# A change to a kernel

A Trainium2 kernel in raw Bass. Each change is traced through the code before it is run; then its result is given, and at the end why.

## The inputs

From the reference program:

~~~python
D_MODEL = 1024
BATCH = 1
SEQ = 256
DEPTH = 2
N_META = 16
D_ATTN = D_MODEL // 2
D_RNN = D_MODEL - D_ATTN
N_HEADS = 8
QK_NOPE = 64
QK_ROPE = 32
QK_HEAD = QK_NOPE + QK_ROPE
V_HEAD = D_ATTN // N_HEADS
Q_LORA = 384
KV_LORA = 256
ROPE_BASE = 10000.0
N_RNN_BLOCKS = 8
RNN_BLOCK = D_RNN // N_RNN_BLOCKS
CONV_W = 4
LRU_C = 8.0
D_FF = 2816
N_EXPERTS = 8
TOP_K = 2
D_FF_EXPERT = 1408
Q_BLOCK = 128
EPS = 1e-6
N_DENSE = (DEPTH + 1) // 2
N_MOE = DEPTH // 2
SPLITS = (Q_LORA, Q_LORA + KV_LORA, Q_LORA + KV_LORA + QK_ROPE, Q_LORA + KV_LORA + QK_ROPE + D_RNN)
D_IN = Q_LORA + KV_LORA + QK_ROPE + 2 * D_RNN
kernel_name = "hymba_mla_rglru_moe_trunk"
~~~

The reference program's inputs, by name, type and shape:

~~~text
x: float32 [1, 256, 1024]
positions: int32 [1, 256]
meta_tokens: float32 [16, 1024]
norm_mix_g: float32 [2, 1024]
w_in: float32 [2, 1024, 1696]
q_norm_g: float32 [2, 384]
w_uq: float32 [2, 384, 768]
kv_norm_g: float32 [2, 256]
w_ukv: float32 [2, 256, 1024]
q_head_g: float32 [2, 96]
k_head_g: float32 [2, 96]
conv_w: float32 [2, 4, 512]
conv_b: float32 [2, 512]
w_a: float32 [2, 8, 64, 64]
b_a: float32 [2, 512]
w_i: float32 [2, 8, 64, 64]
b_i: float32 [2, 512]
lru_lambda: float32 [2, 512]
attn_out_g: float32 [2, 512]
rnn_out_g: float32 [2, 512]
w_out: float32 [2, 1024, 1024]
norm_ffn_g: float32 [2, 1024]
ffn_w_gate: float32 [1, 1024, 2816]
ffn_w_up: float32 [1, 1024, 2816]
ffn_w_down: float32 [1, 2816, 1024]
router_w: float32 [1, 1024, 8]
moe_w_gate: float32 [1, 8, 1024, 1408]
moe_w_up: float32 [1, 8, 1024, 1408]
moe_w_down: float32 [1, 8, 1408, 1024]
~~~

## The kernel

This version passes the check below. Parts that the changes do not touch are left out, as marked.

~~~python
import concourse.bass as bass
from concourse import mybir
from concourse.alu_op_type import AluOpType as ALU
from contextlib import ExitStack, contextmanager
import numpy as np
F32 = mybir.dt.float32
F32R = mybir.dt.float32r
I32 = mybir.dt.int32
U32 = mybir.dt.uint32
ACT = mybir.ActivationFunctionType
AX = mybir.AxisListType
P = 128
D = 1024
KD = D // P
SEQ, NMETA = 256, 16
T = SEQ + NMETA
DEPTH = 2
DH2 = D // 2
CH = DH2 // P
NH, NOPE, ROPE = 8, 64, 32
QKH = NOPE + ROPE
# ... lines 22 to 28 left out
NE, FE = 8, 1408
FEC = FE // P
EPS = 1e-6
TILES = [(0, NMETA), (NMETA, P), (NMETA + P, P)]
RAW = 4
SLOT = 3072
SPL = 4
PIECE = 1536
GC = 256
HALF_A = 6 * P
HALF_B = FE - HALF_A
C_ID, C_LT = 0, P
# ... lines 41 to 52 left out
C_ALL = C_LAST + 2
# ... lines 54 to 76 left out
ROWS = {}
# ... lines 78 to 81 left out
    ROWS[_name] = (_n, _k)
    _n += DEPTH * _k
NROWS = _n
def columns(inputs):
    c = np.zeros((P, P), np.float32)
    for name, (first, per) in ROWS.items():
        a = inputs["q_head_g" if name == "q_rope_g" else name]
        if name == "q_rope_g":
            c[:, first:first + DEPTH] = np.tile(a[:, NOPE:QKH], (1, P // ROPE)).T
# ... lines 91 to 102 left out
class Block:
    def __init__(self, bank, order, before, per_order=0, per_before=0):
        self.bank, self.order, self.before = bank, order, before
        self.per_order, self.per_before = per_order, per_before
    def ready(self, i=0):
        return self.order + 1 + self.per_order * i
    def emptied(self, i=0):
# ... lines 110 to 112 left out
        self.order, self.before, self.blocks, self.turn = 0, [0] * 8, {}, 0
    def add(self, name, bank=None):
        if bank is None:
            bank, self.turn = self.turn % 4, self.turn + 1
        self.blocks[name] = Block(bank, self.order, self.before[bank])
        self.order += 1
        self.before[bank] += 1
# ... lines 120 to 128 left out
        self.eng, self.sem, self.base, self.n = eng, sem, 0, 0
    def link(self, ins):
        ins.then_inc(self.sem, 1)
        self.n += 1
        self.eng.wait_ge(self.sem, self.base + self.n)
# ... lines 134 to 165 left out
def plan_blocks():
    pl = Plan()
    for l in range(DEPTH):
        def add(*name, bank=None):
            pl.add((l, *name), bank)
# ... lines 171 to 221 left out
        for m in range(KD):
            add("wo", m, bank=None if l == 0 else (0, 1, 2, 7, 0, 1, 2, 0)[m])
            if l and m == 4:
                pl.add(("ut", 0, 0), 4)
                pl.add(("ut", 1, 0), 6)
        if l == 0:
            for j, b in enumerate((0, 1, 2, 3)):
                pl.add(("ff0", j), b)
# ... lines 230 to 243 stand in the diff
W0 = SPL
PAIRS = NE // 2
XB, XH = (3, 2), (2, 2)
TURN_A, TURN_B = ((1, 4, 1), (0, 2, 2)), ((1, 4, 2), (0, 1, 3))
META = NH
# ... lines 249 to 255 left out
POWERS, _k = {}, 0
# ... lines 257 to 259 left out
        POWERS[_l, _name] = _k
# ... lines 261 to 265 left out
def build(nc, ins, out):
    pl = plan_blocks()
    B = pl.blocks
    positions = ins["positions"]
    with ExitStack() as ctx:
        def sem(name):
            return ctx.enter_context(nc.semaphore(name))
        def sb(name, shape, dt=F32, to=ctx):
            return to.enter_context(nc.sbuf_tensor(name, shape, dt))
        ps = ctx.enter_context(nc.psum_tensor("ps", [P, 8, 512], F32))
# ... lines 276 to 278 left out
        con = sb("con", [P, C_ALL])
        vec = sb("vec", [P, P])
        hT = sb("hT", [P, KD, T])
        u32 = sb("u32", [P, KD, T])
        other = ExitStack()
        side = sb("side", [P, 4, DH2], to=other)
        other.close()
        uhi = sb("uhi", [P, KD, T], F32R)
        ulo = sb("ulo", [P, KD, T], F32R)
        one = sb("one", [P, 1])
# ... lines 289 to 295 left out
        rv = sb("rv", [P, 5])
# ... lines 297 to 308 left out
        rw = sb("rw", [P, KD, NE])
# ... lines 310 to 316 left out
        qT = sb("qT", [P, NH, T], to=mixer)
# ... lines 318 to 348 left out
        moe = ExitStack()
        acc = sb("acc", [P, 2, D], to=moe)
        sel = sb("sel", [P, 2, NE + 1], to=moe)
        gate = sb("gate", [P, 2, NE + 1], to=moe)
        pos = sb("pos", [P, 2, NE + 1], to=moe)
        lgt = sb("lgt", [P, 2, NE], to=moe)
        pick = sb("pick", [P, 2, 2, NE], to=moe)
        top = sb("top", [P, 2, 8], to=moe)
        topi = sb("topi", [P, 2, 8], U32, to=moe)
        topf = sb("topf", [P, 2, 8], to=moe)
        rtmp = sb("rtmp", [P, 6, NE], to=moe)
# ... lines 360 to 368 stand in the diff
        sg = sb("sg", [P, HALF_A], to=moe)
        act1 = sb("act1", [P, HALF_A], to=moe)
        hact = sb("hact", [P, FE], to=moe)
        heh = sb("heh", [P, FEC, P], F32R, to=moe)
        hel = sb("hel", [P, FEC, P], F32R, to=moe)
        ysb = sb("ysb", [P, 2, D], to=moe)
        moe.close()
# ... lines 376 to 378 left out
        w_used = sem("w_used")
        filled = sem("filled")
        emptied = [sem(f"emptied{b}") for b in range(8)]
        x_in = [sem(f"x{n}_in") for n in range(2)]
        first_in = [sem(f"first{n}_in") for n in range(2)]
# ... lines 384 to 386 left out
        rw_in = sem("rw_in")
# ... lines 388 to 393 left out
        h_done = sem("h_done")
        nsq_done = sem("nsq_done")
        uhi_done = sem("uhi_done")
        ulo_done = sem("ulo_done")
        u_done = sem("u_done")
# ... lines 399 to 401 left out
        var_done = sem("var_done")
        rstd_done = sem("rstd_done")
# ... lines 404 to 447 left out
        top_done = sem("top_done")
        topx = sem("topx")
        nsum_done = sem("nsum_done")
        sel_done = sem("sel_done")
        flag_done = sem("flag_done")
        tok_hi = sem("tok_hi")
        tok_lo = sem("tok_lo")
# ... lines 455 to 459 left out
        xr_free = [sem(f"x{b}_free") for b in range(2)]
        sg_done = sem("sg_done")
# ... lines 462 to 467 stand in the diff
        d_link = sem("d_link")
        p_link = sem("p_link")
        a_link = sem("a_link")
        block = ctx.enter_context(nc.Block())
        ident = con[:, C_ID:C_ID + P]
        def col(name, l, k=0, rows=slice(0, P)):
            first, per = ROWS[name]
            n = first + l * per + k
            return vec[rows, n:n + 1]
        def fill(eng, b, i=0):
            if b.before or b.per_before:
                if isinstance(b.emptied(i), int) and b.emptied(i) == 0:
                    return
                eng.wait_ge(emptied[b.bank], b.emptied(i))
        def bank(b, rows=slice(0, P), cols=slice(0, T)):
# ... lines 483 to 537 left out
        def _(sp):
# ... lines 539 to 543 left out
            def mixer_loads(l):
                pieces = {0: 3, 1: 6, 2: 8, 3: 10, 6: 12, 7: 14, 8: 16, 9: 18, 10: 20, 11: 22}
                for j in range(PER_MIX):
# ... lines 547 to 563 left out
                    if not l and not j:
                        for m in range(QC):
# ... lines 566 to 568 left out
                            if m == 0:
                                half = slice(KD // 2, KD)
# ... lines 571 to 764 left out
        def _(act):
# ... lines 766 to 791 left out
            def take(b, dst, func=ACT.Copy, rows=slice(0, P), cols=slice(0, T), done=None, i=0, **kw):
                act.wait_ge(filled, b.ready(i))
                act.activation(dst, bank(b, rows, cols), func, **kw).then_inc(emptied[b.bank], 1)
            def chunk(phase, c, c0, split_it=True):
                act.wait_ge(h_done, KD * phase + c + 1)
                l, g = divmod(phase, 2)
                if split_it:
                    act.activation(uhi[:, c, c0:T], hT[:, c, c0:T], ACT.Copy,
                                   scale=col(("norm_mix_g", "norm_ffn_g")[g], l, c)).then_inc(uhi_done, 1)
                dst = u32 if split_it else qT
                act.activation(dst[:, c, c0:T], hT[:, c, c0:T], ACT.Square).then_inc(nsq_done, 1)
            def root_all(b, dst, n, done):
                act.wait_ge(filled, b.ready())
                act.activation(dst, bank(b), ACT.Sqrt, bias=eps[:, :], scale=1.0 / n).then_inc(emptied[b.bank], 1)
                act.wait_ge(emptied[b.bank], b.before + 1)
                mark().then_inc(done, 1)
            def root_rows(b, rows):
                act.wait_ge(filled, b.ready())
                act.activation(rr[0:rows, :], bank(b, slice(0, rows)), ACT.Sqrt, bias=eps[0:rows, :])\
                    .then_inc(emptied[b.bank], 1)
                act.wait_ge(emptied[b.bank], b.before + 1)
                mark().then_inc(rows_root, 1)
            def first_high(c):
                act.wait_ge(x_in[c // (KD // 2)], 16)
                act.activation(uhi[:, c, :], hT[:, c, :], ACT.Copy, scale=col("norm_mix_g", 0, c)).then_inc(uhi_done, 1)
            def first_squares(cs):
                for c in cs:
                    act.activation(u32[:, c, :], hT[:, c, :], ACT.Square).then_inc(nsq_done, 1)
            def tables():
# ... lines 821 to 825 left out
                act.activation(spt[:, 1, :], spt[:, 0, :], ACT.Exp, scale=-1.0).then_inc(splus_e, 1)
            def w(e, p, *js):
# ... lines 828 to 833 stand in the diff
            mix(0, 0)
            for c in range(KD // 2, KD):
# ... lines 836 to 841 left out
            for l in range(DEPTH):
# ... lines 843 to 849 left out
                for k, (name, c) in enumerate(IN_BLOCKS[:N_IN - CH]):
                    if (name, c) == ("xr", 1):
                        root_rows(B[l, "latss"], 2 * ROPE)
                    if name == "xr" and c == 0:
                        act.wait_ge(cq_raw, 6 * l + 6)
                        act.activation(u32[:, 0:QC, :], cq[:, :, :], ACT.Square).then_inc(squares, 1)
# ... lines 856 to 930 left out
                def exponential(t, h):
                    lead, n = TILES[t]
# ... lines 933 to 941 left out
                def out_high(t):
                    lead, n = TILES[t]
                    b = B[l, "ot", t]
                    act.wait_ge(filled, b.ready())
                    for c in range(CH):
                        act.activation(mx[:, 0, c, lead:lead + n], ps[:, b.bank, c * P:c * P + n], ACT.Copy,
                                       scale=col("attn_out_g", l, c)).then_inc(mixhi, 1)
# ... lines 949 to 1004 left out
                for t in tl:
                    if t == 2:
                        take(B[l, "rnbc"], rr[:, c0:T], cols=slice(c0, T))
                    out_high(t)
                for m in range(KD):
                    if m < SPL:
                        mix(l, N_IN + SPL + m)
                    if m >= SPL and l == 0:
# ... lines 1013 to 1018 stand in the diff
                    act.wait_ge(n2_filled, 1)
                    act.activation(rsb[:, :], ps[:, 4, 0:T], ACT.Sqrt, bias=eps[:, :], scale=1.0 / D).then_inc(n2_root, 1)
                    def tanh_gate(k):
                        act.wait_ge(gs_done, k)
                        act.activation(tff[:, :, :], gsf[:, :, :], ACT.Tanh, scale=0.5).then_inc(sgff, 1)
                    with act.Fori(0, 5) as i:
                        for g in range(2):
# ... lines 1026 to 1032 left out
                            act.activation(ahi[:, bass.ds(4 * i + 2 * g, 2), :], aff[:, :, :], ACT.Copy).then_inc(ahi_done, 1)
# ... lines 1034 to 1039 left out
                    act.activation(ahi[:, 20:22, :], aff[:, :, :], ACT.Copy).then_inc(ahi_done, 1)
                    for m in range(KD):
                        if m < KD - 2:
# ... lines 1043 to 1054 stand in the diff
                def tokens(low, i):
                    for b in range(4):
                        act.wait_ge(xg_full, 8 * PAIRS * p + 4 * low + b + 1 + 8 * i)
                        act.activation((xel if low else xeh)[:, 2 * b:2 * b + 2, :, :],
                                       ps[:, b, :].rearrange("p (k h n) -> p k h n", k=2, h=2), ACT.Copy).then_inc(xg_free, 1)
                def result(e, side, early=False):
                    act.wait_ge(w_used, W0 + EP * (e + e0 + 1))
                    act.wait_ge(slot_done, e + e0 + 1)
# ... lines 1063 to 1076 stand in the diff
                            act.activation(heh[:, k0:k0 + cnt, :], ps[:, 6 + bk, 0:cnt * P].rearrange("p (k n) -> p k n", k=cnt),
                                           ACT.Copy).then_inc(xr_hi[bk], 1)
                            k0 += cnt
                    if not first:
# ... lines 1081 to 1092 stand in the diff
                    turned(0, TURN_A)
                    w(e, p, 16, 17, 18)
                    if gathers is not None:
                        act.wait_ge(w_used, used + 16)
# ... lines 1097 to 1103 left out
                    if more:
                        w(e + 1, p, 0, 1, 2)
# ... lines 1106 to 1111 stand in the diff
                with act.Fori(0, PAIRS - 2) as i:
                    expert(2 * i + 2, 0, None, True)
# ... lines 1114 to 1126 left out
        def _(dve):
# ... lines 1128 to 1149 left out
            def w(e, p, *js):
                for j in js:
                    land, piece = expert_piece(j)
                    lo(MOES0 + j + EP * NE * p, land + PER_EXPERT * NE * p, piece, e, PER_EXPERT)
# ... lines 1154 to 1171 left out
            for l in range(DEPTH):
# ... lines 1173 to 1249 left out
                for h in range(0, NH, 2):
# ... lines 1251 to 1256 left out
                    two = slice(b.bank, b.bank + 2)
# ... lines 1258 to 1268 left out
                def maxima(t):
                    lead, n = TILES[t]
# ... lines 1271 to 1284 left out
                def turned(t, h):
                    b = B[l, "p", t, h]
                    cols = t * P if h < META else TILES[t][1]
# ... lines 1288 to 1312 left out
                def out_low(t):
                    lead, n = TILES[t]
# ... lines 1315 to 1385 left out
                if l == 0:
                    out_low(0)
# ... lines 1388 to 1393 stand in the diff
                    b = B[l, "wo", m]
                    dve.wait_ge(filled, b.ready())
                    dve.tensor_tensor(rsb[:, c0:T], bank(b, cols=slice(c0, T)), rr[:, c0:T], ALU.mult)\
                       .then_inc(emptied[b.bank], 1)
                    dve.wait_ge(emptied[b.bank], b.before + 1)
                    dve.tensor_tensor(hT[:, m, c0:T], hT[:, m, c0:T], rsb[:, c0:T], ALU.add).then_inc(h_done, 1)
                    dve.wait_ge(h_done, KD * (2 * l + 1) + m + 1)
                    if l:
                        dve.tensor_scalar(u32[:, m, c0:T], hT[:, m, c0:T], col("norm_ffn_g", l, m), None, ALU.mult)\
                           .then_inc(u_done, 1)
                    if m < SPL:
# ... lines 1405 to 1412 stand in the diff
                    dve.wait_ge(n2_root, 1)
                    dve.reciprocal(rsb[:, :], rsb[:, :]).then_inc(rsb_done, 1)
                    def group(banks, k, gate_at, m, lows):
# ... lines 1416 to 1419 left out
                        dve.engine_nop().then_inc(gs_done, 1)
# ... lines 1421 to 1429 left out
                        dve.engine_nop().then_inc(aff_done, 1)
                        dve.wait_ge(ahi_done, k + 1)
                        dve.tensor_tensor(alo[:, bass.ds(m, 2), :], aff[:, :, :], ahi[:, bass.ds(m, 2), :].bitcast(F32),
                                          ALU.subtract).then_inc(alo_done, 1)
# ... lines 1434 to 1445 left out
                    for m in range(KD):
                        i, q = divmod(m, 4)
                        b = B["dn", q]
                        dve.wait_ge(filled, b.ready(i))
                        link(dve.tensor_tensor(gsf[:, m % 2, :], bank(b), rsb[:, :], ALU.mult))
                        dve.engine_nop().then_inc(emptied[b.bank], 1)
                        dve.tensor_tensor(hT[:, m, :], hT[:, m, :], gsf[:, m % 2, :], ALU.add).then_inc(h_done, 1)
                        dve.wait_ge(h_done, 2 * KD + m + 1)
# ... lines 1454 to 1460 left out
            def hot(i, p):
                for t in range(2):
                    for half in range(2):
                        e = 2 * i + half
                        q = dve.tensor_scalar(onehot[:, t, half, :], con[:, C_IOTA + P * p:C_IOTA + P * p + P],
                                              pos[:, t, bass.ds(e, 1)], None, ALU.is_equal)
# ... lines 1467 to 1477 stand in the diff
               .then_inc(emptied[b.bank], 1)
            dve.wait_ge(emptied[b.bank], b.before + 1)
# ... lines 1480 to 1486 left out
            e8 = con[:, C_E8:C_E8 + NE].rearrange("p (a b e) -> p a b e", a=1, b=1).to_broadcast([P, 2, 2, NE])
            chosen = topf[:, :, 0:2].rearrange("p t (j o) -> p t j o", o=1).to_broadcast([P, 2, 2, NE])
            link(dve.tensor_tensor(pick[:, :, :, :], e8, chosen, ALU.is_equal))
            dve.tensor_tensor(sel[:, :, 0:NE], pick[:, :, 0, :], pick[:, :, 1, :], ALU.add).then_inc(sel_done, 1)
# ... lines 1491 to 1512 stand in the diff
            link(dve.tensor_reduce(rtmp[:, 4, 0:1], rtmp[:, 5, :], AX.X, ALU.max))
            dve.tensor_scalar(flag[:, :], rtmp[:, 4, 0:1], float(P), None, ALU.is_gt).then_inc(flag_done, 1)
# ... lines 1515 to 1520 stand in the diff
                link(dve.reciprocal(rtmp[:, 2, 0:2], rtmp[:, 2, 0:2]))
                link(dve.tensor_tensor(rtmp[:, 3, 0:2], rtmp[:, 2, 0:2], rtmp[:, 1, 0:2], ALU.mult))
                def share(j):
                    return rtmp[:, 2 + j, 0:2].rearrange("p (t o) -> p t o", o=1).to_broadcast([P, 2, NE])
                dve.tensor_tensor(pick[:, :, 0, :], pick[:, :, 0, :], share(0), ALU.mult)
                link(dve.tensor_tensor(pick[:, :, 1, :], pick[:, :, 1, :], share(1), ALU.mult))
                link(dve.tensor_tensor(gate[:, :, 1:NE + 1], pick[:, :, 0, :], pick[:, :, 1, :], ALU.add))
                def column(j):
# ... lines 1529 to 1535 stand in the diff
                for t in range(2):
                    for hf in range(2):
                        b = B["ht", t, hf]
                        dve.wait_ge(emptied[b.bank], b.before + 1)
                for bk in range(2):
                    dve.engine_nop().then_inc(xr_free[bk], 1)
            def experts(p):
                e0 = NE * p
                base = [XB[b] * NE * p for b in range(2)]
                hbase = [XH[b] * NE * p for b in range(2)]
                def slots(e, side, full):
# ... lines 1547 to 1553 stand in the diff
                    n0 = [base[bk] + XB[bk] * e for bk in range(2)]
                    used = W0 + EP * (e + e0)
                    two = "p (b n) -> p b n"
                    def turned(k0, bks, k):
                        for bk, cnt, blk in bks:
                            dve.wait_ge(xr_hi[bk], hbase[bk] + k + XH[bk] * e)
                            dve.tensor_tensor(hel[:, k0:k0 + cnt, :], ps[:, 6 + bk, 0:cnt * P].rearrange("p (k n) -> p k n", k=cnt),
                                              heh[:, k0:k0 + cnt, :].bitcast(F32), ALU.subtract).then_inc(xr_free[bk], 1)
                            k0 += cnt
                    def silu(hf, width):
                        dve.wait_ge(sg_done, 2 * (e + e0) + hf + 1)
                        dve.scalar_tensor_tensor(act1[:, 0:2 * width].rearrange(two, b=2), sg[:, 0:2 * width].rearrange(two, b=2),
                                                 1.0, ps[:, 0:2, 0:width], ALU.add, ALU.mult).then_inc(gate_read, 1)
# ... lines 1567 to 1583 stand in the diff
                    w(e, p, 12, 13, 14)
                    silu(1, HALF_B // 2)
# ... lines 1586 to 1613 left out
        def _(pe):
# ... lines 1615 to 1643 left out
            for l in range(DEPTH):
# ... lines 1645 to 1725 left out
                def value_block(t):
                    lead, m = TILES[t]
# ... lines 1728 to 1745 left out
                for part in range(4):
                    for g in range(NH // 2):
# ... lines 1748 to 1751 left out
                        q = pe.matmul(ps[ROPE * g:ROPE * (g + 1), b.bank, 0:T], w, sq, start=(part == 0), stop=(part == 3),
                                      skip_group_check=True)
# ... lines 1754 to 1777 left out
                def score(t):
                    lead, n = TILES[t]
# ... lines 1780 to 1788 left out
                def variance():
# ... lines 1790 to 1792 left out
                    for t in tiles(l):
                        lead, n = TILES[t]
# ... lines 1795 to 1798 left out
                def values(t, p_too=True, o_too=True):
                    lead, n = TILES[t]
# ... lines 1801 to 1803 left out
                    for i in range(len(its) + AHEAD):
# ... lines 1805 to 1821 left out
                        if o_too and i >= AHEAD:
# ... lines 1823 to 1825 left out
                            if g == META:
                                pe.wait_ge(v0_done, l + 1)
                                pe.matmul(ps[0:n, o, :], pT[:, META % 3, 0:n], vt[:, 0, :], start=(t == 0), stop=True,
                                          skip_group_check=True).then_inc(filled, 1)
                            else:
                                for j in range(t):
                                    q = pe.matmul(ps[0:n, o, g * VH:(g + 1) * VH], pT[:, g % 3, j * P:(j + 1) * P],
                                                  vt[:, j + 1, g * VH:(g + 1) * VH], start=(g == 0 and j == 0), stop=False,
                                                  skip_group_check=True)
# ... lines 1835 to 1854 left out
                def scale_spread():
                    b = B[l, "rnbc"]
                    fill(pe, b)
                    pe.wait_ge(rn_power, 2 * (l + 1))
                    for t in tiles(l):
                        lead, n = TILES[t]
                        q = pe.matmul(ps[:, b.bank, lead:lead + n], rnr[0:n, t:t + 1].to_broadcast([n, P]), ident[0:n, 0:n],
                                      start=True, stop=True)
                    q.then_inc(filled, 1)
                halves = range(4)
                def chosen(c):
# ... lines 1866 to 1879 stand in the diff
                        if c % 4 == 0:
                            fill(pe, b)
# ... lines 1882 to 1900 stand in the diff
                    fill(pe, b)
                    dense_block(b, SPLIT0[l] + N_IN + m, range(CH, KD), P, c0, mix_in, stop=False)
# ... lines 1903 to 1910 left out
                for m in range(KD):
                    b = B[l, "wo", m]
                    if m not in halves:
# ... lines 1914 to 1925 stand in the diff
                        for m in range(4):
                            chunk_ready(s + m, i, per)
                            pe.wait_ge(emptied[banks[m]], emp[m])
                            for kk in range(KD):
# ... lines 1930 to 1933 left out
                                q = matmul3(pe, ps[:, banks[m], 0:T], (whi[:, sl, at:at + P], wlo[:, sl, at:at + P]),
                                            (uhi[:, kk, :], ulo[:, kk, :]), kk == 0, kk == KD - 1)
                            q.then_inc(filled, 1)
                            if not per and m == 0:
                                pe.wait_ge(emptied[4], B["ff", 0].before)
                                pe.wait_ge(nsq_done, 2 * KD)
                                total(4, u32, KD).then_inc(n2_filled, 1)
# ... lines 1941 to 1956 left out
                    for m in range(KD):
                        i, q = divmod(m, 4)
                        if m >= 2:
                            b = B["dn", q]
# ... lines 1961 to 1971 stand in the diff
            before = con[:, C_LT:C_LT + P]
            every = one[:, :].to_broadcast([P, P])
# ... lines 1974 to 1990 stand in the diff
                e0 = NE * p
                base = [XB[b] * NE * p for b in range(2)]
                def room(bk, k):
                    pe.wait_ge(xr_free[bk], k + 1)
                def gather(part, banks):
                    for b in banks:
                        for c in range(2):
                            at = (2 * b + c) * P
                            for t in range(2):
                                m = pe.matmul(ps[:, b, c * 2 * P:(c + 1) * 2 * P], part[:, t * D + at:t * D + at + P],
                                              onehot[:, t, :, :], start=(t == 0), stop=(t == 1))
                        m.then_inc(xg_full, 1)
                def gather_low(i):
                    for b in range(4):
                        pe.wait_ge(xg_free, 8 * PAIRS * p + b + 1 + 8 * i)
                        if isinstance(i, int) and not i and not p:
                            pe.wait_ge(tok_lo, 1 + b // 2)
                        gather(tokl, (b,))
                def expert(e, half, pair, gathers, first=False):
                    n0 = [base[b] + XB[b] * e for b in range(2)]
# ... lines 2011 to 2013 left out
                    def hidden(hf, kind, width, js):
                        for c in js:
                            sl = weights(8 * hf + 4 * kind + c)
                            if c == 0:
                                pe.wait_ge((gate_read, hact_done)[kind], 2 * (e + e0) + hf + 1)
                            if not half and not hf and not kind:
                                pe.wait_ge(xg_free, 8 * PAIRS * p + (6, 6, 7, 8)[c] + 8 * pair)
                            for k in range(2):
                                kk = 2 * c + k
                                for xs, ws in ((xeh, (whi, wlo)), (xel, (whi,))):
                                    for w in ws:
                                        for n in range(2):
                                            at = k * 2 * width + n * width
                                            q = pe.matmul(ps[:, 2 * kind + n, 0:width], xs[:, kk, half, :],
                                                          w[:, sl, at:at + width],
                                                          start=(kk == 0 and xs is xeh and w is whi),
                                                          stop=(kk == KD - 1 and xs is xel), skip_group_check=True)
                            q.then_inc(w_used, 1)
# ... lines 2032 to 2039 left out
                    def down(*js):
                        for j in js:
                            sl = weights(j)
                            c, n = divmod(j - 16, 2)
                            for k in range(2 if c == 3 else 3):
                                kk = 3 * c + k
                                for xs, w in ((heh, whi), (heh, wlo), (hel, whi)):
                                    at = k * 512
                                    q = pe.matmul(ps[:, 4 + n, :], xs[:, kk, :], w[:, sl, at:at + 512],
# ... lines 2049 to 2065 stand in the diff
                    hidden(1, 1, HALF_B // 2, range(4))
                    if gathers is not None:
                        pe.wait_ge(hot_done, PAIRS * p + 1 + gathers)
                        pe.wait_ge(gate_read, 2 * (e + e0) + 3)
                        gather(tokh, (0, 1))
                    pe.wait_ge(xr_free[1], n0[1] + 2)
                    pe.wait_ge(xr_free[0], n0[0] + 3)
                    if p or not first:
                        pe.wait_ge(y_done, e + e0)
                    down(16)
                    pe.wait_ge(hact_done, 2 * (e + e0) + 3)
# ... lines 2077 to 2083 left out
                    pe.wait_ge(xr_free[1], n0[1] + 3)
                    pe.wait_ge(xr_free[0], n0[0] + 4)
# ... lines 2086 to 2128 left out
~~~

## The check

Each version is built for the chip and then run in the instruction-level simulator with its race detector on. The run must end, and the outputs must be finite and agree with the reference within bounds. A version can fail by a data race, a semaphore race, a deadlock, NaN or inf, wrong values, a read of memory that it has not written, or a refusal by the build. The simulator fills memory that was never written with NaN and refuses most reads of bytes that still belong to an earlier tile.

## Change 1, to the kernel above

~~~diff
--- before.py
+++ after.py
@@ -230,14 +230,15 @@
             pl.loop("ff", [4, 5, 6, 7, 0, 1, 2, 3], 5)
             pl.loop("dn", [4, 5, 6, 7], 2)
         else:
-            add("n2ss", bank=2)
             pl.add("lg", 3)
             pl.add(("ut", 0, 1), 5)
             pl.add(("ut", 1, 1), 7)
+            for t in range(2):
+                pl.add(("ht", t, 0), 4 + 2 * t)
             pl.add("cum", 3)
+            add("n2ss", bank=2)
             for t in range(2):
-                for hf in range(2):
-                    pl.add(("ht", t, hf), 4 + 2 * t + hf)
+                pl.add(("ht", t, 1), 5 + 2 * t)
     return pl
 PER_EXPERT = 12
 EP = 2 * PER_EXPERT
@@ -360,9 +361,9 @@
         flag = sb("flag", [P, 1], I32, to=moe)
         onehot = sb("onehot", [P, 2, 2, P], F32R, to=moe)
         wtok = sb("wtok", [P, 2, NE], to=moe)
-        gcol = sb("gcol", [P, 2, NE, 4], F32R, to=moe)
-        gsel = sb("gsel", [P, 2, 2, 4], F32R, to=moe)
-        slotg = sb("slotg", [P, 2], to=moe)
+        gcol = sb("gcol", [P, 2, NE, 6], F32R, to=moe)
+        gsel = sb("gsel", [P, 2, 2, 6], F32R, to=moe)
+        slotg = sb("slotg", [P, 2, 3], to=moe)
         sloti = sb("sloti", [P, 2], I32, to=moe)
         xeh = sb("xeh", [P, KD, 2, P], F32R, to=moe)
         xel = sb("xel", [P, KD, 2, P], F32R, to=moe)
@@ -462,6 +463,7 @@
         gate_read = sem("gate_read")
         hact_done = sem("hact_done")
         gates_done = sem("gates_done")
+        rwg_done = sem("rwg_done")
         slot_done = sem("slot_done")
         y_done = sem("y_done")
         scattered = sem("scattered")
@@ -828,6 +830,12 @@
                 for j in js:
                     land, piece = expert_piece(j)
                     split(MOES0 + j + EP * NE * p, land + PER_EXPERT * NE * p, piece, e, PER_EXPERT)
+            def tokens_high(hf):
+                for t in range(2):
+                    b = B["ut", t, hf]
+                    act.wait_ge(filled, b.ready())
+                    v = slice(t * D + hf * 512, t * D + hf * 512 + 512)
+                    act.activation(uhi[:, :, :].rearrange("p k t -> p (k t)")[:, v], ps[:, b.bank, :], ACT.Copy)                       .then_inc(tok_hi, 1)
             act.wait_ge(vec_in, 16)
             for c in range(KD // 2):
                 first_high(c)
@@ -1013,6 +1021,8 @@
                         ff(m - SPL)
                     if SPL <= m < KD - 1 and l == 1:
                         w(0, 0, m - SPL)
+                    if m == KD - 2 and l == 1:
+                        tokens_high(0)
                     chunk(2 * l + 1, m, c0, split_it=l == 0)
                 if l == 0:
                     mark(ACT.Sqrt)
@@ -1043,12 +1053,10 @@
                             ff(48 + 2 * m)
                             ff(49 + 2 * m)
                             chunk(2, m, 0)
+            tokens_high(1)
             for hf in range(2):
                 for t in range(2):
-                    act.wait_ge(filled, B["ut", t, hf].ready())
-                    act.wait_ge(rstd_done, POWERS[1, "n2"])
-                    act.activation(uhi[:, :, :].rearrange("p k t -> p (k t)")[:, t * D + hf * 512:t * D + hf * 512 + 512],
-                                   ps[:, B["ut", t, hf].bank, :], ACT.Copy, scale=rv[:, t + 3:t + 4]).then_inc(tok_hi, 1)
+                    take(B["ht", t, hf], acc[:, t, hf * 512:hf * 512 + 512], cols=slice(0, 512))
             def experts(p):
                 e0 = NE * p
                 base = [XB[b] * NE * p for b in range(2)]
@@ -1063,14 +1071,15 @@
                     if p or not early:
                         act.wait_ge(scattered, 16 * (e + e0 - 1))
                     act.activation(ysb[:, side, :], ps[:, 4:6, :].rearrange("p b n -> p (b n)"), ACT.Copy,
-                                   scale=slotg[:, side:side + 1]).then_inc(y_done, 1)
+                                   scale=slotg[:, side, 0:1]).then_inc(y_done, 1)
                 def expert(e, half, gathers, more, first=False):
                     n0 = [base[bk] + XB[bk] * e for bk in range(2)]
                     used = W0 + EP * (e + e0)
                     def sigmoid(hf, width):
                         act.wait_ge(w_used, used + 8 * hf + 4)
+                        act.wait_ge(slot_done, e + e0 + 1)
                         act.activation(sg[:, 0:2 * width].rearrange("p (b n) -> p b n", b=2), ps[:, 0:2, 0:width],
-                                       ACT.Tanh, scale=0.5).then_inc(sg_done, 1)
+                                       ACT.Tanh, scale=slotg[:, half, 1:2]).then_inc(sg_done, 1)
                     def turned(k0, bks):
                         for bk, cnt, blk in bks:
                             act.wait_ge(xr_full[bk], n0[bk] + blk)
@@ -1081,12 +1090,6 @@
                         result(e - 1, 1 - half, early=isinstance(e, int) and e < 3)
                     w(e, p, 3, 4, 5, 6)
                     sigmoid(0, HALF_A // 2)
-                    if first and not p:
-                        act.wait_ge(top_done, 1)
-                        act.activation(rtmp[:, 1, 0:2], rtmp[:, 0, 0:2], ACT.Exp).then_inc(topx, 1)
-                        for t in range(2):
-                            for hf in range(2):
-                                take(B["ht", t, hf], acc[:, t, hf * 512:hf * 512 + 512], cols=slice(0, 512))
                     w(e, p, 7, 8, 9, 10, 11, 12, 13, 14)
                     sigmoid(1, HALF_B // 2)
                     w(e, p, 15)
@@ -1106,6 +1109,9 @@
                 if p:
                     w(0, p, 0, 1, 2)
                 tokens(False, 0)
+                if not p:
+                    act.wait_ge(top_done, 1)
+                    act.activation(rtmp[:, 1, 0:2], rtmp[:, 0, 0:2], ACT.Exp).then_inc(topx, 1)
                 tokens(True, 0)
                 expert(0, 0, None, True, True)
                 expert(1, 1, 1, True)
@@ -1388,6 +1394,19 @@
                 out_low(1)
                 out_low(2)
                 dve.engine_nop().then_inc(mixlo, 1)
+                if l:
+                    g0 = ROWS["norm_ffn_g"][0] + l * KD
+                    dve.wait_ge(rw_in, 16)
+                    dve.tensor_tensor(rw[:, :, :], rw[:, :, :], vec[:, g0:g0 + KD].rearrange("p (k o) -> p k o", o=1)
+                                      .to_broadcast([P, KD, NE]), ALU.mult).then_inc(rwg_done, 1)
+                def tokens_low(t, hf):
+                    b = B["ut", t, hf]
+                    dve.wait_ge(tok_hi, 2 * hf + t + 1)
+                    v = slice(t * D + hf * 512, t * D + hf * 512 + 512)
+                    dve.tensor_tensor(ulo[:, :, :].rearrange("p k t -> p (k t)")[:, v], ps[:, b.bank, :],
+                                      uhi[:, :, :].rearrange("p k t -> p (k t)")[:, v].bitcast(F32), ALU.subtract)                       .then_inc(emptied[b.bank], 1)
+                    if t:
+                        dve.engine_nop().then_inc(tok_lo, 1)
                 b = B[l, "rnbc"]
                 dve.wait_ge(emptied[b.bank], b.before + 1)
                 for m in range(KD):
@@ -1405,8 +1424,11 @@
                         mix(l, N_IN + SPL + m)
                     elif l == 0:
                         ff(m - SPL)
-                    elif m < KD - 1:
+                    elif m < KD - 2:
                         w(0, 0, m - SPL)
+                    elif m == KD - 2:
+                        tokens_low(0, 0)
+                        tokens_low(1, 0)
                     if l == 0:
                         low_chunk(1, m, c0)
                 if l == 0:
@@ -1467,11 +1489,6 @@
                 q.then_inc(hot_done, 1)
             def hot_gates(i):
                 dve.tensor_copy(gsel[:, :, :, :], gcol[:, :, bass.ds(2 * i, 2), :])
-            dve.wait_ge(w_used, W0)
-            b = B[1, "n2ss"]
-            dve.wait_ge(filled, b.ready())
-            dve.tensor_scalar(rv[:, 3:5], ps[:, b.bank, 0:2], 1.0 / D, EPS, ALU.mult, ALU.add).then_inc(var_done, 1)
-            dve.engine_nop().then_inc(emptied[b.bank], 1)
             b = B["lg"]
             dve.wait_ge(filled, b.ready())
             dve.tensor_copy(lgt[:, :, :], ps[:, b.bank, 0:2 * NE].rearrange("p (t e) -> p t e", t=2))\
@@ -1491,22 +1508,18 @@
             dve.wait_ge(sel_done, 1)
             last = con[:, C_LAST:C_LAST + 2].rearrange("p (t o) -> p t o", o=1).to_broadcast([P, 2, NE])
             link(dve.scalar_tensor_tensor(wtok[:, :, :], sel[:, :, 0:NE], 1.0, last, ALU.subtract, ALU.mult))
+            tokens_low(0, 1)
             b = B["cum"]
             dve.wait_ge(filled, b.ready())
             link(dve.tensor_tensor(pos[:, :, 0:NE], ps[:, b.bank, 0:2 * NE].rearrange("p (t e) -> p t e", t=2),
                                    wtok[:, :, :], ALU.add))
             dve.engine_nop().then_inc(emptied[b.bank], 1)
             hot(0, 0)
-            for hf in range(2):
-                for t in range(2):
-                    b = B["ut", t, hf]
-                    dve.wait_ge(tok_hi, 2 * hf + t + 1)
-                    v = slice(t * D + hf * 512, t * D + hf * 512 + 512)
-                    dve.scalar_tensor_tensor(ulo[:, :, :].rearrange("p k t -> p (k t)")[:, v], ps[:, b.bank, :],
-                                             rv[:, t + 3:t + 4], uhi[:, :, :].rearrange("p k t -> p (k t)")[:, v].bitcast(F32),
-                                             ALU.mult, ALU.subtract)\
-                       .then_inc(emptied[b.bank], 1)
-                dve.engine_nop().then_inc(tok_lo, 1)
+            b = B[1, "n2ss"]
+            dve.wait_ge(filled, b.ready())
+            dve.tensor_scalar(rv[:, 3:5], ps[:, b.bank, 0:2], 1.0 / D, EPS, ALU.mult, ALU.add).then_inc(var_done, 1)
+            dve.engine_nop().then_inc(emptied[b.bank], 1)
+            tokens_low(1, 1)
             dve.engine_nop().then_inc(hact_done, 1)
             dve.engine_nop().then_inc(gate_read, 1)
             link(dve.tensor_tensor(rtmp[:, 5, :], pos[:, 0, 0:NE], sel[:, 0, 0:NE], ALU.add))
@@ -1515,6 +1528,7 @@
             link(dve.tensor_tensor(rtmp[:, 0, 0:2], top[:, :, 1], top[:, :, 0], ALU.subtract))
             dve.wait_ge(rstd_done, POWERS[1, "n2"])
             dve.tensor_tensor(rtmp[:, 0, 0:2], rtmp[:, 0, 0:2], rv[:, 3:5], ALU.mult).then_inc(top_done, 1)
+            w(0, 0, 2)
             def shares():
                 dve.wait_ge(topx, 1)
                 link(dve.tensor_scalar(rtmp[:, 2, 0:2], rtmp[:, 1, 0:2], 1.0, None, ALU.add))
@@ -1529,7 +1543,11 @@
                     return gcol[:, :, :, j:j + 1].rearrange("p t e o -> p t (e o)")
                 token = con[:, C_TOK:C_TOK + 2].rearrange("p (t o) -> p t o", o=1).to_broadcast([P, 2, NE])
                 dve.tensor_copy(column(0), token)
-                dve.tensor_scalar(column(3), token, 0.0, None, ALU.mult)
+                dve.tensor_scalar(column(5), token, 0.0, None, ALU.mult)
+                link(dve.tensor_scalar(rtmp[:, 4, 0:2], rv[:, 3:5], 0.5, None, ALU.mult))
+                half_scale = rtmp[:, 4, 0:2].rearrange("p (t o) -> p t o", o=1).to_broadcast([P, 2, NE])
+                link(dve.tensor_copy(column(3), half_scale))
+                dve.tensor_tensor(column(4), half_scale, column(3).bitcast(F32), ALU.subtract)
                 link(dve.tensor_copy(column(1), gate[:, :, 1:NE + 1]))
                 link(dve.tensor_tensor(column(2), gate[:, :, 1:NE + 1], column(1).bitcast(F32), ALU.subtract))
                 dve.tensor_copy(gsel[:, :, :, :], gcol[:, :, 0:2, :]).then_inc(gates_done, 1)
@@ -1547,7 +1565,10 @@
                     dve.wait_ge(xr_full[0], full)
                     if p or not isinstance(e, int) or e >= 2:
                         dve.wait_ge(scattered, 16 * (e + e0 - 1))
-                    dve.tensor_reduce(slotg[:, side:side + 1], ps[:, 6, 1:3], AX.X, ALU.add)
+                    two = ps[:, 6, 1:5].rearrange("p (a b) -> p a b", a=2)
+                    link(dve.tensor_reduce(slotg[:, side, 0:2], two, AX.X, ALU.add))
+                    half_scale = slotg[:, side, 1:2]
+                    dve.scalar_tensor_tensor(slotg[:, side, 2:3], half_scale, 2.0, half_scale, ALU.mult, ALU.mult)
                     dve.tensor_copy(sloti[:, side:side + 1], ps[:, 6, 0:1]).then_inc(slot_done, 1)
                     dve.engine_nop().then_inc(xr_free[0], 1)
                 def expert(e, half, hot_next, more, first=False):
@@ -1567,17 +1588,18 @@
                     def times_up(hf, width):
                         dve.wait_ge(w_used, used + 8 * hf + 8)
                         dve.wait_ge(gate_read, 2 * (e + e0) + hf + 2)
-                        half = slice(HALF_A * hf, HALF_A * hf + 2 * width)
-                        dve.scalar_tensor_tensor(hact[:, half].rearrange(two, b=2), act1[:, 0:2 * width].rearrange(two, b=2), 0.5,
-                                                 ps[:, 2:4, 0:width], ALU.mult, ALU.mult).then_inc(hact_done, 1)
-                    w(e, p, 3, 4, 5, 6)
-                    silu(0, HALF_A // 2)
+                        cols = slice(HALF_A * hf, HALF_A * hf + 2 * width)
+                        dve.scalar_tensor_tensor(hact[:, cols].rearrange(two, b=2), act1[:, 0:2 * width].rearrange(two, b=2),
+                                                 slotg[:, half, 2:3], ps[:, 2:4, 0:width], ALU.mult, ALU.mult)                           .then_inc(hact_done, 1)
                     if first and not p:
                         shares()
+                    w(e, p, 3, 4)
+                    slots(e, half, n0[0] + 1)
+                    w(e, p, 5, 6)
+                    silu(0, HALF_A // 2)
                     w(e, p, 7, 8, 9, 10)
                     times_up(0, HALF_A // 2)
                     w(e, p, 11)
-                    slots(e, half, n0[0] + 1)
                     if hot_next is not None:
                         hot_gates(hot_next)
                         hot(hot_next, p)
@@ -1866,14 +1888,15 @@
                     b = B["lg"]
                     if c == 0:
                         fill(pe, b)
-                        pe.wait_ge(rw_in, 16)
-                    pe.wait_ge(u_done, c + 1)
+                        pe.wait_ge(rwg_done, 1)
+                    pe.wait_ge(h_done, KD * (2 * l + 1) + c + 1)
                     for t in range(2):
                         lead, n = TILES[t + 1]
-                        q = pe.matmul(ps[:, b.bank, t * NE:(t + 1) * NE], u32[:, c, lead:lead + n], rw[:, c, :],
+                        q = pe.matmul(ps[:, b.bank, t * NE:(t + 1) * NE], hT[:, c, lead:lead + n], rw[:, c, :],
                                       start=(c == 0 and t == 0), stop=(c == KD - 1), skip_group_check=True)
                     if c == KD - 1:
                         q.then_inc(filled, 1)
+                    pe.wait_ge(u_done, c + 1)
                     for t in range(2):
                         b = B["ut", t, c // 4]
                         lead, n = TILES[t + 1]
@@ -1882,19 +1905,6 @@
                         q = pe.transpose(ps[:, b.bank, c % 4 * P:c % 4 * P + P], u32[:, c, lead:lead + n], ident)
                         if c % 4 == 3:
                             q.then_inc(filled, 1)
-                def squares_of(c):
-                    b = B[l, "n2ss"]
-                    if c == 0:
-                        fill(pe, b)
-                        pe.matmul(ps[0:1, b.bank, 511:512], one[:, :], one[:, :], start=True, stop=True).then_inc(w_used, W0)
-                        pe.wait_ge(nsum_done, KD - 2)
-                    else:
-                        pe.wait_ge(nsq_done, 4 * KD)
-                    for t in range(2):
-                        lead, n = TILES[t + 1]
-                        q = pe.matmul(ps[:, b.bank, t:t + 1], qT[:, c, lead:lead + n], one[:, :], start=(c == 0 and t == 0),
-                                      stop=(c == KD - 1), skip_group_check=True)
-                    return q
                 pe.wait_ge(rnlo, l + 1)
                 for m in halves:
                     b = B[l, "wo", m]
@@ -1914,12 +1924,9 @@
                         fill(pe, b)
                     dense_block(b, SPLIT0[l] + N_IN + m, range(CH) if m in halves else range(KD), P, c0, mix_in,
                                 start=m not in halves).then_inc(filled, 1)
-                    if l and m == KD - 1:
-                        squares_of(0)
                     if l and m:
                         chosen(m - 1)
                 if l == 1:
-                    squares_of(KD - 1).then_inc(filled, 1)
                     chosen(KD - 1)
                 else:
                     def group(banks, s, per, i, emp):
@@ -1961,11 +1968,15 @@
                             pe.wait_ge(emptied[b.bank], b.emptied(i))
                             down(m, 0)
                         down(m, 1).then_inc(filled, 1)
-            def unused(times):
-                for _ in range(times):
-                    pe.matmul(ps[:, 1, 0:T], ident, con[:, 0:T], start=True, stop=True)
-            pe.wait_ge(emptied[1], pl.before[1])
-            unused(2)
+            def hidden_state(t, hf):
+                lead, n = TILES[t + 1]
+                b = B["ht", t, hf]
+                fill(pe, b)
+                for c in range(4):
+                    q = pe.transpose(ps[:, b.bank, c * P:(c + 1) * P], hT[:, 4 * hf + c, lead:lead + n], ident)
+                q.then_inc(filled, 1)
+            hidden_state(0, 0)
+            hidden_state(1, 0)
             b = B["cum"]
             fill(pe, b)
             pe.wait_ge(sel_done, 1)
@@ -1974,17 +1985,20 @@
             pe.matmul(ps[:, b.bank, 0:2 * NE], before, sel[:, :, 0:NE], start=True, stop=False, skip_group_check=True)
             pe.matmul(ps[:, b.bank, 0:NE], every, sel[:, 1, 0:NE], start=False, stop=True, skip_group_check=True)\
               .then_inc(filled, 1)
-            unused(3)
             tokh = uhi[:, :, :].rearrange("p k t -> p (k t)")
             tokl = ulo[:, :, :].rearrange("p k t -> p (k t)")
-            def hidden_state(t):
+            b = B[1, "n2ss"]
+            fill(pe, b)
+            pe.matmul(ps[0:1, b.bank, 511:512], one[:, :], one[:, :], start=True, stop=True).then_inc(w_used, W0)
+            pe.wait_ge(nsum_done, KD - 2)
+            pe.wait_ge(nsq_done, 4 * KD)
+            for t in range(2):
                 lead, n = TILES[t + 1]
-                for hf in range(2):
-                    b = B["ht", t, hf]
-                    fill(pe, b)
-                    for c in range(4):
-                        q = pe.transpose(ps[:, b.bank, c * P:(c + 1) * P], hT[:, 4 * hf + c, lead:lead + n], ident)
-                    q.then_inc(filled, 1)
+                for c in (0, KD - 1):
+                    q = pe.matmul(ps[:, b.bank, t:t + 1], qT[:, c, lead:lead + n], one[:, :], start=(c == 0), stop=(c == KD - 1))
+            q.then_inc(filled, 1)
+            hidden_state(0, 1)
+            hidden_state(1, 1)
             for b in range(4):
                 pe.wait_ge(emptied[b], pl.before[b])
             def experts(p):
@@ -2049,17 +2063,15 @@
                                                   start=(kk == 0 and xs is heh and w is whi),
                                                   stop=(kk == FEC - 1 and xs is hel), skip_group_check=True)
                             q.then_inc(w_used, 1)
-                    hidden(0, 0, HALF_A // 2, range(4))
-                    if first and not p:
-                        hidden_state(0)
-                        hidden_state(1)
-                    hidden(0, 1, HALF_A // 2, range(4))
+                    hidden(0, 0, HALF_A // 2, range(3))
                     room(0, n0[0])
                     if first and not p:
                         pe.wait_ge(gates_done, 1)
                     for t in range(2):
-                        q = pe.matmul(ps[:, 6, 0:4], onehot[:, t, half, :], gsel[:, t, half, :], start=(t == 0), stop=(t == 1))
+                        q = pe.matmul(ps[:, 6, 0:6], onehot[:, t, half, :], gsel[:, t, half, :], start=(t == 0), stop=(t == 1))
                     q.then_inc(xr_full[0], 1)
+                    hidden(0, 0, HALF_A // 2, (3,))
+                    hidden(0, 1, HALF_A // 2, range(4))
                     hidden(1, 0, HALF_B // 2, range(4))
                     pe.wait_ge(hact_done, 2 * (e + e0) + 2)
                     turn(0, TURN_A)
~~~

### Trace

1. Diff in order.
- Plan: bank sequence becomes lg 3, ut01 5, ut11 7, ht00 4, ht10 6, cum 3, n2ss 2, ht01 5, ht11 7.
- `gcol`/`gsel` go from 4 to 6 columns, `slotg` becomes [P,2,3], and `rwg_done` is new.
- ACT: `tokens_high(0)` at m=6 and `tokens_high(1)` after the loop, without scale. The four `take(B["ht"...], acc...)` move from expert 0 to directly after them. The result scale is `slotg[...,0:1]`, the tanh scale is `slotg[...,1:2]` with a `slot_done` wait, and Exp moves between the two `tokens` calls.
- DVE: `rw` is multiplied by g in place; `tokens_low` is split; the waits on `w_used >= W0` and n2ss ahead of `lgt` go, and n2ss is read after `hot(0, 0)`. `w(0,0,2)` comes later; `shares` and `slots` come earlier.
- PE: the router reads `hT`; `squares_of` becomes a block after cum; `unused` goes; `hidden_state` is halved; the slot matmul has 6 columns and sits after three pieces.

2. Does PE fill in plan order? `chosen(3)` at m=4 gives ut00 and ut10. `chosen(7)` gives lg, ut01, ut11. Then come hidden (0,0) and (1,0), cum, n2ss, hidden (0,1) and (1,1). This equals the plan, so each `filled` value names its own block.

3. Early bank 4/6 use. `fill` for ht00 waits for the `emptied[4]` increment of `tokens_low(0, 0)`. DVE waits `tok_hi >= 1` for bank 4 and 2 for bank 6, so ACT and DVE never share a bank there. ACT's `tokens_high(0)` at m=6 needs only ut00/ut10, which need `h_done`/`u_done` of chunk 3. No cycle arises.

4. Router. `rw` times `vec[:, g0:g0+KD]` is [P,8,8] against [P,8,1] broadcast; h·(g·rw) equals (h·g)·rw. PE waits `rwg_done` once and `h_done` 24+c+1. The rw load's issue place is left out, so DVE's earlier `rw_in` wait cannot be closed completely.

5. Arithmetic. With s = r/2, tanh(s·g') is right. `act1` = (1+tanh)·g'. The factor `slotg[...,2]` = s·2·s = r²/2, giving r·g'·(1+tanh)/2 · r·u' = silu(r·g')·(r·u'). Columns are 0 token, 1-2 gate, 3-4 half scale, 5 zero; `ps[:, 6, 1:5]` as a=2, b=2 sums (1,2) and (3,4). Correct. All six columns are written before `gsel`: column 4 is followed by linked operations on the same queue.

6. n2ss flags. t=0: c=0 start, c=7 accumulate; t=1: c=0 start. The second start clears the bank's written bits, not data, and column 0 is already complete. This agrees with what the Trainium skill's PSUM page states about `first_mm`. Values hold.

7. Slot timing. First expert: `hidden(0,0,range(3))` needs pieces 0-2, and DVE has done `w(0,0,2)`. `gates_done` comes from `shares`, which waits `topx`; ACT issues that after `tokens(False,0)`. Piece 3 then needs DVE `w(3,4)`, placed before `slots`. ACT's `slot_done` wait is met. For e >= 2 the `scattered` wait still guards `slotg[side]`. `times_up` reads column 2 after `silu`, whose `sg_done` passed ACT's `slot_done` wait. The new `link` inside `slots` also runs inside the counted loop; how the link base advances there is left out, so that stays unresolved.

8. Removed waits: what did DVE's n2ss wait protect besides the PSUM bank? The squares for layer 1 lie in `qT`: `dst = u32 if split_it else qT`. `qT` is allocated `to=mixer`, shape [P,8,272], 8704 bytes. `acc`, 8192 bytes, is the first tensor on the `moe` stack. `moe` is entered after the mixer tensors and closed for reuse, just like `other`. Before, `lgt`, `pick`, `sel` and `onehot` were written only after `filled` reached n2ss, thus after PE had read `qT`; `acc` was written inside expert 0. Every moe write shown was behind the last `qT` read.

9. New order. PE: ht00 and ht10 filled, cum (waits `sel_done`), then `pe.wait_ge(nsum_done, KD - 2)` and reads of `qT[:, 0]` and `qT[:, 7]`. ACT: `tokens_high(1)`, then `take(B["ht", 0, 0], acc[:, 0, 0:512])`, which waits only for `filled` of ht00, before n2ss in the plan. Nothing orders that write after the `qT` reads, nor after the folding counted by `nsum_done`. DVE writes `lgt`, `pick`, `sel` and `onehot` before n2ss as well.

10. Do the bytes coincide? If mixer and moe start at one base and `qT` is first there, `qT[:,0]` is bytes 0-1087, inside `acc[:,0,0:512]` (0-2047), and `qT[:,7]` is 7616-8703, inside the end of `acc` and the small router tensors. If a tensor such as a 3264-byte one comes first, `qT[:,0]` is still inside `acc`. Only a `qT` beyond about 8 KiB escapes `acc`. The mixer opening and closing lines are left out, so the overlap is likely, not shown.

11. Would it deadlock? PE's cum needs `sel_done`; DVE reaches it with lg only. `tokens_low(0,1)` needs ACT's `tokens_high(1)`, already possible. n2ss needs `nsum_done`, which depends on ACT's squares, issued before. No cycle.

12. Remaining: `w_used` still gains W0 once before experts. Space growth is about 200 bytes. Scalar operands are legal [P,1] SBUF columns.

13. Weighing: arithmetic, plan order and slot handshake close. The open fault is the loss of order between the last `qT` reads and the first moe writes (`acc` by ACT, `lgt`/`pick`/`onehot` by DVE). With shared bytes it is a write against a read by another engine that no semaphore orders, and it would be met before the experts. The forecast is a data race, with moderate confidence because the allocation base is unseen.

Verdict before the run: it fails with a data race (chance of passing: 40 in 100).

### Result

The version failed with a data race.

~~~text
RaceCondition: Single-core race (core 0)
READ(slotg) without proper synchronization with prior op WRITE(slotg) which is DVE instruction #861, but this READ is only synchronized with DVE instructions through #858.
Prior Instruction I-4429 : DVE TensorReduce wait:S[scattered]>=R[DVE_tmp_4426] out=[dt.float32@slotg_set:[[6, 128], [1, 2]]] in=[dt.float32@ps_set+3073:[[4096, 128], [2, 2], [1, 2]]] op=AluOpType.add axis=AxisListType.X  update:S[d_link]++1
Current Instruction I-4431 : DVE TensorScalarPtr wait:S[d_link]>=97 out=[dt.float32@slotg_set+2:[[6, 128], [1, 1]]] in=[dt.float32@slotg_set+1:[[6, 128], [1, 1]], 2, dt.float32@slotg_set+1:[[6, 128], [1, 1]]] op0=AluOpType.mult reverse0=False op1=AluOpType.mult reverse1=False apply_transpose=False is_tensor_scalar_addr=False is_scalar_tensor_tensor=True is_tensor_tensor_scan=False negate_second_output=False 
~~~

## Trying a fix

DVE instruction #861, the `tensor_reduce` in `slots`, writes `slotg` columns 0 and 1. The next instruction reads column 1 behind `S[d_link]>=97`, synchronized only through #858. `link` adds 1 to its Python count when the code is traced, so inside the counted loop its wait is one fixed number. Experts 2, 3 use it first. Each later iteration raises `d_link` again, but 97 is already reached and the wait orders nothing. The change's `link(...)` in `slots` sets this off; step 7 left it open. A repair of this wait needs a threshold that grows with the expert. A semaphore of its own, raised once per expert by the reduce, can use `e + e0 + 1`, as `slot_done` does. `slot_done` itself must still cover `sloti`. No other `link` is printed inside a counted loop.

~~~diff
--- before.py
+++ after.py
@@ -465,4 +465,5 @@
         gates_done = sem("gates_done")
         rwg_done = sem("rwg_done")
+        slot_sum = sem("slot_sum")
         slot_done = sem("slot_done")
         y_done = sem("y_done")
@@ -1567,5 +1568,6 @@
                         dve.wait_ge(scattered, 16 * (e + e0 - 1))
                     two = ps[:, 6, 1:5].rearrange("p (a b) -> p a b", a=2)
-                    link(dve.tensor_reduce(slotg[:, side, 0:2], two, AX.X, ALU.add))
+                    dve.tensor_reduce(slotg[:, side, 0:2], two, AX.X, ALU.add).then_inc(slot_sum, 1)
+                    dve.wait_ge(slot_sum, e + e0 + 1)
                     half_scale = slotg[:, side, 1:2]
                     dve.scalar_tensor_tensor(slotg[:, side, 2:3], half_scale, 2.0, half_scale, ALU.mult, ALU.mult)
~~~

Each expert adds one to `slot_sum` before DVE waits for exactly `e + e0 + 1`, so the read of `slotg` column 1 follows its own reduce in every iteration. Column 2 reaches `times_up` through `slot_done` and `sg_done`. The new costs are one semaphore and one register expression. The first experts already ran, which weighs against the feared `qT` race; a later fault in the loop or in the left-out tail remains possible. Chance of passing: 84 in 100.

The patched version passed the check.

The run confirms that a threshold of `e + e0 + 1` on its own semaphore orders the read; the patched version was not run on a chip. It cures the fault. It adds one semaphore and gives up no part of the change. "Experts 2, 3 use it first" is loose on the number: `slotg_set+2` is side 0, so 97 belongs to the even expert, and the odd one's `link` likely has 98. That both sites lie in the loop rests on left-out lines and the register wait.

## Why change 1 failed

The rule that decides is in the code: `link` computes `self.base + self.n` while the kernel is traced, and where the base does not advance with the loop, an increment repeated at run time meets a target that does not move. Before the change `slots` held no DVE read of `slotg`; its reduce and `tensor_copy` both read PSUM, so nothing there needed a link. The Trainium skill's VectorE page adds that the DRAIN does not make a same-engine read-after-write safe, and reports stale reads measured on trn2. A chip would likely be harmed; the version was not run there.

The trace in hindsight. The forecast named the right kind of failure, but by a wrong cause. Step 7 touched the fault, "how the link base advances there is left out, so that stays unresolved", and dropped it; the printed lines give only `self.base + self.n`, and the fixed `S[d_link]>=97` in the message shows that the base did not advance.
Step 13 is false in "arithmetic, plan order and slot handshake close", as to the slot handshake.
Steps 8 to 10 pursued `qT` against `acc`, `lgt`, `pick` and `onehot`, resting on left-out mixer lines. The patched version keeps that order and shows no race, so step 13's "The open fault" is not one in the simulator; whether by addresses or by unseen waits stays open.
Step 4 also rested on left-out lines.

To carry over. When a helper that counts semaphore increments in Python is newly called inside a hardware loop, check whether its wait target advances with each trip; if the semaphore only rises, a constant target is already met from the second trip on.
